# A change to a kernel

A Trainium2 kernel in Tile. Each change is traced through the code before it is run; then its result is given, and at the end why.

## The inputs

From the reference program:

~~~python
D_MODEL = 2048
BATCH = 1
SEQ = 512
DEPTH = 1
PLE_DIM = 256
A_HEADS = 16
A_KV_GROUPS = 4
A_REP = A_HEADS // A_KV_GROUPS
HEAD_DIM = 64
A_WIDTH = A_HEADS * HEAD_DIM
A_KV_WIDTH = A_KV_GROUPS * HEAD_DIM
CMP_LEN = 32
CMP_STRIDE = 16
CMP_RATIO = CMP_LEN // CMP_STRIDE
SEL_BLOCK = 64
SEL_TOP_N = 16
WINDOW = 512
Q_BLOCK = 128
FORCE_BONUS = 1000.0
B_WIDTH = D_MODEL // 2
B_GROUPS = 8
B_GROUP_DIM = B_WIDTH // B_GROUPS
B_CHUNK = 128
N_BRANCHES = 2
NEG = -1e30
EPS = 1e-6
IN_SPLITS = [A_WIDTH,
             6 * A_KV_WIDTH,
             3 * A_HEADS,
             A_WIDTH,
             2 * B_WIDTH,
             B_WIDTH,
             N_BRANCHES * D_MODEL]
IN_WIDTH = int(sum(IN_SPLITS))
SPLIT_IDX = [int(c) for c in np.cumsum(IN_SPLITS)[:-1]]
kernel_name = "hybrid_nsa_gmlp_gated_block"
_drawn_inputs = setup_inputs
def setup_inputs(seed: int = 0) -> dict:
    key = jax.random.key(seed)
    ks = jax.random.split(key, 24)
    f32 = jnp.float32
    nrm = lambda k, shape, sc: jax.random.normal(k, shape, f32) * sc
    L = DEPTH
    return {
        "x": nrm(ks[0], (BATCH, SEQ, D_MODEL), 1.0),
        "p": nrm(ks[1], (DEPTH, BATCH, SEQ, PLE_DIM), 1.0),
        "norm_g": 1.0 + nrm(ks[2], (L, D_MODEL), 0.05),
        "w_in": nrm(ks[3], (L, D_MODEL, IN_WIDTH), D_MODEL ** -0.5),
        "cmp_pe_k": nrm(ks[4], (L, CMP_LEN, HEAD_DIM), 0.1),
        "cmp_w1_k": nrm(ks[5], (L, CMP_LEN, HEAD_DIM, HEAD_DIM), (CMP_LEN * HEAD_DIM) ** -0.5),
        "cmp_w2_k": nrm(ks[6], (L, HEAD_DIM, HEAD_DIM), HEAD_DIM ** -0.5),
        "cmp_pe_v": nrm(ks[7], (L, CMP_LEN, HEAD_DIM), 0.1),
        "cmp_w1_v": nrm(ks[8], (L, CMP_LEN, HEAD_DIM, HEAD_DIM), (CMP_LEN * HEAD_DIM) ** -0.5),
        "cmp_w2_v": nrm(ks[9], (L, HEAD_DIM, HEAD_DIM), HEAD_DIM ** -0.5),
        "ln_v_g": 1.0 + nrm(ks[10], (L, B_WIDTH), 0.05),
        "ln_v_b": nrm(ks[11], (L, B_WIDTH), 0.02),
        "sgu_w": nrm(ks[12], (L, B_GROUPS, B_CHUNK, B_CHUNK), B_CHUNK ** -0.5),
        "sgu_b": 1.0 + nrm(ks[13], (L, B_GROUPS, B_CHUNK), 0.05),
        "w_up_a": nrm(ks[14], (L, A_WIDTH, D_MODEL), A_WIDTH ** -0.5),
        "w_up_b": nrm(ks[15], (L, B_WIDTH, D_MODEL), B_WIDTH ** -0.5),
        "w_out": nrm(ks[16], (L, D_MODEL, D_MODEL), D_MODEL ** -0.5),
        "w_ple": nrm(ks[17], (L, PLE_DIM, D_MODEL), PLE_DIM ** -0.5),
        "w_ple_gate": nrm(ks[18], (L, D_MODEL, D_MODEL), D_MODEL ** -0.5),
        "final_g": 1.0 + nrm(ks[19], (D_MODEL,), 0.05),
    }
def setup_inputs(seed=0):
    import zlib
    import numpy as np
    out = dict(_drawn_inputs(seed))
    spreads = {}
    factors = {'norm_g': 2.693,
     'cmp_pe_k': 8.0,
     'cmp_w1_k': 4.451,
     'cmp_w2_k': 4.421,
     'cmp_pe_v': 21.044,
     'ln_v_g': 8.0,
     'ln_v_b': 33.621,
     'sgu_b': 6.026}
    for name, (base, spread) in spreads.items():
        noise = np.random.default_rng([zlib.crc32(name.encode()), seed]).standard_normal(out[name].shape)
        drawn = base * np.exp(spread * noise) if base else spread * noise
        out[name] = __import__('jax').numpy.asarray(drawn.astype(out[name].dtype))
    for name, factor in factors.items():
        out[name] = (out[name] * factor).astype(out[name].dtype)
    return out
~~~

## The kernel

This version passes the check below. Parts that the changes do not touch are left out, as marked.

~~~python
import math
from collections import deque
from contextlib import ExitStack
from functools import partial
import numpy as np
import concourse.bass as bass
import concourse.tile as tile
from concourse import mybir
from concourse._compat import with_exitstack
from concourse.masks import make_identity
F32 = mybir.dt.float32
F32R = mybir.dt.float32r
# ... lines 13 to 17 left out
P = 128
S = 512
D = 2048
TT = S // P
# ... lines 22 to 24 left out
HD = 64
# ... lines 26 to 61 left out
def probe(nc, banks, w, f, ident):
    lo, up = slice(0, 64), slice(64, 128)
    rows = (lo, up)
# ... lines 65 to 67 left out
    def turns(n):
        for i in range(n):
            for b, h in zip((0, 1), rows):
                nc.tensor.transpose(banks[b][:, i * 64:i * 64 + 64], f[h, i * P:i * P + P], ident[h, h])
    def rows_64(n):
        for i in range(n):
            for b, h in zip((0, 1), rows):
# ... lines 75 to 84 left out
def kernel_body(ctx: ExitStack, tc: tile.TileContext, x, p, norm_g, w_in,
# ... lines 86 to 95 left out
    stream = ctx.enter_context(tc.tile_pool(name="stream", bufs=3))
# ... lines 97 to 146 left out
    def high(hi, src, scale=None):
# ... lines 148 to 151 left out
    def low(hi, lo, src, scale=None):
# ... lines 153 to 157 left out
    def split(hi, lo, src, scale=None, later=False):
# ... lines 159 to 167 left out
    last_sub, before, spots = [], [], {}
# ... lines 169 to 192 left out
    def add_job(job):
# ... lines 194 to 197 left out
        if job.kind == "S":
# ... lines 199 to 208 left out
            if job.reload:
                first = [("b11", 0), ("b12", 0)] + [(t, j) for j in range(1, half // 2) for t in ("b12", "b11")]
                for tag, j in first + [(t, j) for t in ("b22", "b11'", "b21") for j in range(half // 2)]:
# ... lines 212 to 237 left out
        first = 0
        while first < job.kt:
            n = min(job.per_load, job.kt - first)
            li = add_load("raw", weights(job, first, n, job.c0), n, job.cols)
            for k in range(first, first + n, job.per_sub):
                last_sub[li] = len(subs)
                subs.append((job, k, min(job.per_sub, first + n - k), (li, first)))
            first += n
    raw, parts = {}, {}
# ... lines 247 to 249 left out
    def load_to(i):
        while state["loads"] <= min(i, len(loads) - 1):
            tag, src, n, cols = loads[state["loads"]]
            if tag == "raw":
                t = stream.tile([P, n, cols], F32, tag="raw", name="raw")
# ... lines 255 to 319 left out
    def split_to(i, more=1, lows=True):
        while state["high"] < len(subs):
# ... lines 322 to 326 left out
            if job.kind == "S" and narrow(job, k):
                hi = [stream.tile([P, job.cols], F32R, tag="hi", name="hi", bufs=4) for _ in range(2)]
# ... lines 329 to 338 left out
            else:
                hi = stream.tile([P, n, job.cols], F32R, tag="hi", name="hi", bufs=4)
# ... lines 341 to 347 left out
        while state["low"] <= min(i, state["high"] - 1):
            job, k, n, ld = subs[state["low"]]
            pt = parts[state["low"]]
            if job.kind == "S" and narrow(job, k):
                pt[1] = [stream.tile([P, job.cols], F32R, tag="lo", name="lo") for _ in range(2)]
# ... lines 353 to 361 left out
            else:
                pt[1] = stream.tile([P, n, job.cols], F32R, tag="lo", name="lo")
# ... lines 364 to 380 left out
    def slow_one():
# ... lines 382 to 387 left out
    def pop():
        state["late"] += state["rate"]
        while state["late"] >= 1:
            state["late"] -= 1
            slow_one()
# ... lines 393 to 570 left out
    def parts_later(hi, lo, src, then=None, at=deferred):
        def second():
# ... lines 573 to 575 left out
        def first():
            high(hi, src)
            (lows_behind if at is behind else deferred).append(second)
        at.append(first)
    stores = {"6": [], "3": []}
    third = {}
    def h_chunk(c, temps, homes):
# ... lines 583 to 591 left out
        def put_7(src):
            o = [(stream if c == 3 else third["p"]).tile([P, 2, 256], F32R, tag=tag, name="h_" + tag, bufs=n if c == 3 else 1)
# ... lines 594 to 638 left out
    def turn_k(b, hf):
# ... lines 640 to 644 left out
        sl, rows = slice(256 * hf, 256 * hf + 256), (slice(0, 64), slice(64, 128))
        for a in range(2):
            for e in range(2):
                nc.scalar.copy(ob_h[rows[e], kk(b, 2 * a + e), sl], ps[rows[e], a * 256:a * 256 + 256])
        def lows():
            for a in range(2):
                for e in range(2):
                    g = kk(b, 2 * a + e)
                    nc.vector.tensor_tensor(out=ob_l[rows[e], g, sl], in0=ps[rows[e], a * 256:a * 256 + 256],
                                            in1=ob_h[rows[e], g, sl].bitcast(F32), op=ALU.subtract)
# ... lines 655 to 679 left out
    qs, held = {}, []
# ... lines 681 to 741 left out
    dram = ctx.enter_context(tc.tile_pool(name="dram", bufs=1, space=bass.MemoryType.DRAM))
# ... lines 743 to 780 left out
    u_dram, vn_dram, zb_dram = (dram.tile([S, 1024], F32, name=n) for n in ("u_d", "vn_d", "zb_d"))
    mix = {}
# ... lines 783 to 799 left out
    def evac_quad(final, place=None, tiles=True, then=None, negate=False):
        keep = {}
        def e(p, ps):
            if p in "156":
                tag, pool, bufs = {"1": ("s1", quad["pool"], 2), "5": ("hi", stream, 4), "6": ("lo", stream, 3)}[p]
# ... lines 805 to 835 left out
            else:
                for t in range(2):
# ... lines 838 to 840 left out
                    final(2 + t, 0, stream.tile([P, 512], F32, tag="hi", name="c21", bufs=4) if tiles else None, ps[t])
# ... lines 842 to 854 left out
    def final_u(t, c, o, src):
        nc.scalar.activation(o, src, AF.Gelu_apprx_tanh)
        later(lambda: nc.gpsimd.dma_start(u_dram[block(t, c)], o))
# ... lines 858 to 877 left out
    def final_zb(t, c, o, src):
        g = mix["pool"].tile([P, 512], F32, tag="v", name="g", bufs=2)
        nc.scalar.activation(g, src, AF.Tanh, scale=0.5)
        def rest():
            nc.vector.scalar_tensor_tensor(out=o, in0=g, scalar=1.0, in1=src, op0=ALU.add, op1=ALU.mult)
            nc.gpsimd.dma_start(zb_dram[block(t, c)], o)
# ... lines 884 to 942 left out
    def evac_out(p, ps):
        added = {"1": 0, "2": 0, "7": 2, "4": 2, "6": 2}.get(p)
        negated = {"1": 0, "7": 2, "5": 2, "3": 0}.get(p)
        for t in range(2 if negated is not None else 0):
            o = stream.tile([P, 512], F32, tag="hi", name="term", bufs=4)
# ... lines 948 to 999 left out
    def evac_wide(p, ps, cb):
        if p in "256":
            for t in range(2):
                tag, pool, n = ("s1", quad["pool"], 2) if p == "6" and cb else ("lo", stream, 3) if p == "6" else ("hi", stream, 4)
# ... lines 1004 to 1006 left out
        if p in "137":
# ... lines 1008 to 1010 left out
            if cb:
                background.extend([nothing] * (4 * (q == "a")) + finish_rows(q))
# ... lines 1013 to 1015 left out
    def finish_last(t, ps):
        x2, ple = (wide_rows(n)[:, t, :512] for n in ("xd", "pled"))
        sg = stream.tile([P, 512], F32, tag="hi", name="sg", bufs=4)
# ... lines 1019 to 1047 left out
    def end_row(ps):
        xd, ple = wide_rows("xd")[:, 0, 512:], wide_rows("pled")[:, 0, 512:]
        mean_to(2, 1)
        sg = stream.tile([P, 512], F32, tag="hi", name="sg", bufs=4)
# ... lines 1052 to 1056 left out
    def keep_half(ps):
        o = keeps["side"] = stream.tile([P, 512], F32, tag="lo", name="kept", bufs=3)
# ... lines 1059 to 1072 left out
    def last_halves(ps, cols):
        xc, xd = (wide_rows(n) for n in ("xc", "xd"))
        r2, r3 = rest[:, 2:3], rest[:, 3:4]
        sg = stream.tile([P, 512], F32, tag="hi", name="sg", bufs=4)[:, cols]
        if not cols.start:
            keeps["o"] = stream.tile([P, 512], F32, tag="lo", name="weighed", bufs=3)
# ... lines 1079 to 1105 left out
    with tc.tile_pool(name="xin", bufs=4, side="right") as xin:
# ... lines 1107 to 1196 left out
    def weight_sum(job, q, p, first, second):
# ... lines 1198 to 1203 left out
        return [lambda: nc.gpsimd.dma_start(o, of(first)),
                lambda: nc.gpsimd.dma_start(o, of(second), accum_op=ALU.add)]
    slow.extend(lambda r=slice(t * P, t * P + P): nc.gpsimd.dma_start(x2_dram[r, 512:1024], x[r, 512:1024]) for t in range(TT))
    summed = [j for j in jobs if j.sums]
    for group in (summed[0:2], summed[2:3], summed[3:4]):
        for p, first, second in (("5", "b12", "b11"), ("7", "b22", "b12"), ("6", "7", "b11"), ("4", "6", "b21")):
            chains = [weight_sum(job, q, p, first, second) for job in group for q in range(job.kt // 4)]
# ... lines 1211 to 1232 left out
    with tc.tile_pool(name="cmp", bufs=1) as cmp:
# ... lines 1234 to 1269 left out
        for n in range(2):
            src = b[:, n * NCMP:(n + 1) * NCMP].rearrange("p (s o e) -> p e o s", s=2, o=8)
            for e, rows in enumerate((slice(0, 64), slice(64, 128))):
                h, l = (tok[rows, :, n, i, 0, NCMP:] for i in range(2))
                high(h, src[rows, e])
                deferred.append(partial(low, h, l, src[rows, e]))
# ... lines 1276 to 1289 left out
        for n, (rows, other) in enumerate(sides):
            for m in range(8):
# ... lines 1292 to 1296 left out
                if m == 7:
                    nc.tensor.matmul(hid[n][:, :2 * width], wh, both, start=False, stop=True)
                    nc.scalar.copy(moved_b[rows], hid[n][other, :2 * width])
                    nc.scalar.copy(moved_a[rows], hid[n][rows, width:2 * width])
# ... lines 1301 to 1308 left out
        for n, (rows, _) in enumerate(sides):
            nc.vector.tensor_tensor(out=moved_a[rows], in0=hid[n][rows, :width], in1=moved_a[rows], op=ALU.add)
# ... lines 1311 to 1360 left out
    slots = []
# ... lines 1362 to 1434 left out
        lo = att.tile([P, S], F32R, tag="ptl", name="ptl", bufs=3)
        split(hi[:, :w], lo[:, :w], b[:, :w], later=True)
        moved[s, bi] = (hi, lo)
    def values(s, bi):
# ... lines 1439 to 1441 left out
        hi, lo = moved.pop((s, bi))
# ... lines 1443 to 1445 left out
        for e, (j, k) in enumerate(bl[bi]):
            w = vt[:, br[j], k, g]
            first = br[j] == 0 and bi == 0 and e == 0
            last = br[j] == 1 and bi == len(bl) - 1 and e == len(bl[bi]) - 1
            nc.tensor.matmul(o, w, hi[:, e * 256:e * 256 + 256], start=first, stop=False)
# ... lines 1451 to 1487 left out
    def cmp_parts(g):
        for r in range(4):
            rows, cols = slice(32 * r, 32 * r + 32), slice((r % 2) * HD, (r % 2) * HD + HD)
            h, l = (vcb[rows, j, cols] for j in (0, 1 + r // 2))
            nc.gpsimd.tensor_copy(h, vc[rows, g])
            nc.gpsimd.tensor_tensor(out=l, in0=vc[rows, g], in1=h.bitcast(F32), op=ALU.subtract)
# ... lines 1494 to 1597 left out
        for at, e in enumerate(events):
# ... lines 1599 to 1619 left out
    mix["pool"] = ph_mix.enter_context(tc.tile_pool(name="mix", bufs=1))
    tmp_pool.update(p=quad["pool"], n=3, tag="hs")
    load_next()
    wn, ws = ([mix["pool"].tile([P, 4, P], F32, tag=tags[i], name=n, bufs=2 if tags == "vv" else 1) for i in range(2)]
              for n, tags in (("wn", "vv"), ("ws", ("g0", "g1"))))
    tri = mix["pool"].tile([P, P], F32, tag="w", name="tri")
# ... lines 1626 to 1638 left out
    def put_steps(w, c, dst, scale, negated=False):
        def put(n, tags, places, sl=slice(0, 512)):
            def f():
                width = sl.stop - sl.start
                h = mix["pool"].tile([P, S], F32R, tag=tags[0], name="pt_" + tags[0], bufs=2 if tags[0] == "v" else 1)
                if len(tags) == 2:
                    l = mix["pool"].tile([P, S], F32R, tag=tags[1], name="pt_" + tags[1])
# ... lines 1646 to 1668 left out
    def oa_chunk(c):
        w = {}
        def load():
            for n, f in (("1", c), ("2", c + 4)):
                w[n] = mix["pool"].tile([P, S], F32, tag="v", name="oa_f", bufs=2)
                nc.gpsimd.dma_start(w[n], o32_dram[:, f])
        put, sums_13, sums_24 = put_steps(w, c, oa_dram, 0.5)
        return ([load] + 5 * [nothing] + [put("2", ("g0", "g1"), (5, 6))] + 3 * [nothing]
                + [put("1", ("g0",), (0,), lo_t), sums_13, sums_24, put("1", ("g1",), (2, 4)), nothing, put("2", ("g0",), (3, 1))])
    def nothing():
# ... lines 1679 to 1681 left out
    def merged_sums():
# ... lines 1683 to 1685 left out
        def parts(hi, lo, src, scale=None):
# ... lines 1687 to 1689 left out
            c = k // 2
            if c not in wholes:
                wholes[c] = ring(c, F32).rearrange("p h (a t) -> p h a t", a=2)
            nc.scalar.mul(wholes[c][:, :, k % 2], b.rearrange("p (h t) -> p h t", h=2), scale)
        def first(k, b, scale):
            o = wholes[(k - 8) // 2][:, 1, k % 2]
            deferred.append(lambda: nc.vector.scalar_tensor_tensor(out=o, in0=b[:, hi_t], scalar=scale, in1=o,
                                                                   op0=ALU.mult, op1=ALU.subtract))
        def third(c):
            _, _, a21, a11 = halves(c)
            thirds[c] = stream.tile([P, 2, 256], F32, tag="lo", name="third")
            sub(thirds[c], a11, a21)
        def second(c):
            _, _, s1, s2 = halves(c)
            add(s2, s2, s1)
        def fourth(c):
            _, k2, s4, s2 = halves(c)
            sub(s4, s2, act_h(k2, lo_t))
            sub(s4, s4, act_l(k2, lo_t))
        def parts_7(c):
            k1 = halves(c)[0]
            parts(act_h(k1, hi_t), act_l(k1, hi_t), thirds[c])
        def parts_of_sum(p, at, scale=None):
            def f(c):
                k1 = halves(c)[0]
                parts(sum_part(p, k1, lo_t), sum_part(p, k1, hi_t), halves(c)[at], scale)
            return f
        plan = [[] for _ in range(28)]
        for c in range(4):
            for f, piece in ((second, 9 + c),
                             (parts_of_sum("6", 3, -1.0), 10 + c), (parts_of_sum("5", 2), 14 + c), (fourth, 18 + c),
                             (parts_of_sum("3", 2), 20 + c)):
                plan[piece].append(partial(f, c))
        cs = (2, 3, 0, 1)
        sevens = [lambda n=n: [f(cs[n - i]) for i, f in ((1, parts_7), (0, third)) if 0 <= n - i < 4] for n in range(5)]
        return whole, first, sevens, [lambda fs=fs: [f() for f in fs] for fs in plan]
    def s4_chunk(c, new_sum=new_sum):
        k1, k2 = slice(2 * c, 2 * c + 2), slice(2 * c + 8, 2 * c + 10)
        w = {}
        def first():
            o = w["o"] = new_sum()
            sub(o, act_h(k2, lo_t), sum_part("6", k1, lo_t))
            sub(o, o, sum_part("6", k1, hi_t))
        def second():
            o = w["o"]
            add(o, o, act_l(k2, lo_t))
            parts_later(sum_part("3", k1, lo_t), sum_part("3", k1, hi_t), o)
        return [first, second]
    nc.gpsimd.memset(tri, 1.0)
    nc.gpsimd.affine_select(out=tri, in_=tri, pattern=[[1, P]], compare_op=ALU.is_ge, fill=0.0,
                            base=0, channel_multiplier=-1)
    state["pops"] = 1.33
    fill(20)
    b = bank("o", "ps_b")
    nc.tensor.transpose(b[:, :P], bn, ident)
    nc.vector.tensor_copy(sgu_bt, b[:, :8])
    fill(4)
    for hf in range(2):
        b = bank("o", "ps_w")
        for j in range(4):
            nc.tensor.transpose(b[:, j * P:j * P + P], wn[hf][:, j], ident)
        nc.vector.tensor_tensor(out=ws[hf], in0=b.rearrange("p (g t) -> p g t", g=4),
                                in1=tri.unsqueeze(1).to_broadcast([P, 4, P]), op=ALU.mult)
        nc.gpsimd.dma_start(ws_dram[:, 4 * hf:4 * hf + 4], ws[hf])
        fill(4)
    for c in range(4):
        background.extend(oa_chunk(c))
    finish("vn")
    state.update(rate=0.5, step=0)
    fill(4 * 22)
    state["rate"] = 0
    assert not background
    finish("zb")
    assert not background
    def aggregate():
        for t in range(TT):
            nc.vector.bn_aggr(mv[:, t], bst[:, t])
        nc.scalar.activation(sd, mv[:, :, 1], AF.Sqrt, bias=eps_t)
        nc.vector.reciprocal(sd, sd)
        nc.vector.scalar_tensor_tensor(out=shift, in0=mv[:, :, 0], scalar=-1.0, in1=sd, op0=ALU.mult, op1=ALU.mult)
    def group(g, both):
        w = {}
        cols = slice(g * P, g * P + P)
        def grab(name, src, tag, bufs):
            w[name] = mix["pool"].tile([P, TT, P], F32, tag=tag, name="mix_" + name, bufs=bufs)
            nc.gpsimd.dma_start(w[name], src[:, cols].rearrange("(t p) c -> p t c", p=P))
        def first():
# ... lines 1777 to 1786 stand in the diff
            nc.scalar.copy(w["h"], w["v"])
            w["l"] = stream.tile([P, TT, P], F32R, tag="hi", name="mix_l", bufs=4)
            nc.vector.tensor_tensor(out=w["l"], in0=w["v"], in1=w["h"].bitcast(F32), op=ALU.subtract)
        def normal():
            for t in range(TT):
                nc.scalar.activation(w["v"][:, t], w["v"][:, t], AF.Identity, scale=sd[:, t:t + 1], bias=shift[:, t:t + 1])
        def affine():
            w["p"] = stream.tile([P, 2, P], F32R, tag="hi", name="mix_p", bufs=4)
            nc.scalar.copy(w["p"][:, 0], w["w"])
            for i, op in enumerate((ALU.mult, ALU.add)):
                nc.vector.tensor_tensor(out=w["v"], in0=w["v"], in1=w["n"][:, i].unsqueeze(1).to_broadcast([P, TT, P]), op=op)
            nc.vector.tensor_tensor(out=w["p"][:, 1], in0=w["w"], in1=w["p"][:, 0].bitcast(F32), op=ALU.subtract)
        def spatial():
            b = bank(quad["spare"], "ps_sv")
            for n, (i, v) in enumerate(((0, "h"), (0, "l"), (1, "h"))):
                nc.tensor.matmul(b, w["p"][:, i], w[v].rearrange("p t c -> p (t c)"), start=n == 0, stop=n == 2)
            def gate():
                u, z = (w[n].rearrange("p t c -> p (t c)") for n in "uz")
                nc.vector.scalar_tensor_tensor(out=u, in0=b, scalar=sgu_bt[:, g:g + 1], in1=u, op0=ALU.add, op1=ALU.mult)
                nc.vector.tensor_tensor(out=u, in0=u, in1=z, op=ALU.mult)
            deferred.append(gate)
        def turn():
            b = bank(quad["spare"], "ps_ob")
            for t in range(TT):
                nc.tensor.transpose(b[:, t * P:t * P + P], w["u"][:, t], ident)
            def keep():
                if g < 4:
                    o = both["1"] = stream.tile([P, S], F32, tag="lo", name="ob_f", bufs=3)
                else:
# ... lines 1816 to 1822 stand in the diff
        put, sums_13, sums_24 = put_steps(both, c, ob_dram, None, negated=True)
        def sums_put():
            sums_24()
            put("1", ("g0",), (2, 4))()
        return (group(c, both) + group(c + 4, both) + [nothing, put("2", ("g0", "g1"), (5, 6)), nothing, nothing,
                put("1", ("v",), (0,), lo_t), sums_13, sums_put, nothing, put("2", ("g1",), (3, 1)), nothing])
    background.append(aggregate)
    for c in range(4):
        background.extend(group_pair(c))
    state["pops"] = 1.42
    state["rate"] = 0
    for q in range(3):
        finish(f"m{q}")
    fill(4 * 8)
    def load_slot(slot, src, i, t):
        t = t.rearrange("p a s -> p (a s)").rearrange("p (h k s) -> p h k s", h=2, k=4)
        nc.gpsimd.dma_start(t, src[:, i])
        slot["1563724"[i]] = t
    load_oa, load_ob = partial(load_slot, oa_slot, oa_dram), partial(load_slot, ob_slot, ob_dram)
    for i in range(2):
        load_oa(i, ob_h[:, 4 * i:4 * i + 4])
    fill(4 * 8)
    for i in range(2):
        load_oa(2 + i, ob_l[:, 4 * i:4 * i + 4])
    for i in range(2):
        load_oa(4 + i, new_s4(i))
    finish("m3")
    assert not background and not slow
    ph_mix.close()
    xp = ctx.enter_context(tc.tile_pool(name="xp", bufs=1, side="right"))
    def new_x(dtype=F32):
        t = xp.tile([P, 4, S], dtype, tag="x", name="x")
        return t
    load_oa(6, new_x(F32R))
    load_gate_a(0)
    fill(4 * 4)
    load_gate_a(1)
    finish("ua0")
    assert not slow
    slow.extend(gate_slow)
    state.update(late=0, rate=0.4)
    def gates_a(cgs):
        background.extend(lambda cg=cg, t=t: gate_a(cg, t) for cg in cgs for t in range(TT))
    state["pops"] = 1
    gates_a((0, 1))
    load_gate_a(2)
    fill(4 * 4)
    for i in range(2):
        load_ob(i, ob_h[:, 4 * i:4 * i + 4])
    load_gate_a(3)
    fill(4 * 4)
    for i in range(2):
        load_ob(2 + i, ob_l[:, 4 * i:4 * i + 4])
    state["rate"] = 0
    fill(4 * 2)
    load_ob(4, new_s4(0))
    finish("ua1")
    assert not background
    load_ob(5, new_s4(1))
    gates_a((2, 3))
    fill(4)
    load_ob(6, new_x(F32R))
    fill(6)
    load_gate_b(1)
    fill(8)
    load_gate_b(0)
    def turn_merged(i, banks, fills, each):
        fills = list(fills)
        for cg in (2 * i + 1, 2 * i):
            src, scale = parts_of["h"][cg], -0.5 if cg % 2 else 0.5
            if cg % 2:
                dest = [new_part(q, cg - j) for j, q in enumerate("ll")]
            for j in (0, 2):
                pair = [bank(banks[2 - cg % 2 * 2 + j // 2], "ps_m") for e in range(2)]
                for e, b in enumerate(pair):
                    for t in range(TT):
                        c = (j + e) * P
                        nc.tensor.transpose(b[:, t * P:t * P + P], src[:, t, c:c + P], ident)
                k = 4 * cg + j
                if cg % 2:
# ... lines 1903 to 1924 left out
    whole, first, sevens, plan = merged_sums()
# ... lines 1926 to 1932 left out
    def load_x(cg, t, src=x):
# ... lines 1934 to 1957 left out
    def third_sum(c):
        a = whole[0, c]
        o = stream.tile([P, 2, 256], F32, tag="lo", name="third", bufs=3)
# ... lines 1961 to 1964 left out
        hi, lo = (stream.tile([P, 2, 256], F32R, tag=tag, name="third", bufs=n) for tag, n in (("hi", 4), ("lo", 3)))
# ... lines 1966 to 1980 left out
        a = whole[0, c]
        o = a[:, :, hi_t]
        nc.vector.scalar_tensor_tensor(out=o, in0=o, scalar=-1.0, in1=a[:, :, lo_t], op0=ALU.mult, op1=ALU.subtract)
        parts_at("6", c, o)
    def sum_3(c):
        o = whole[0, c][:, :, hi_t]
        nc.vector.scalar_tensor_tensor(out=o, in0=o, scalar=-1.0, in1=whole[1, c][:, :, lo_t], op0=ALU.mult, op1=ALU.subtract)
        parts_at("3", c, o)
    def tasks(f, *cs):
        background.extend(partial(f, c) for c in cs)
    load_x(0, new_x())
    background.extend(plan)
    fill(4)
    turn_merged(1, "oggg", (4, 12, 7, 1), first)
    finish("wo0")
    assert not background
    fill(8)
    state.update(pops=1, between=True)
    turn_x2(0, "gg", (4, 4))
    load_x(1, new_x(), x2_dram)
    tasks(third_sum, 0, 1)
    fill(4 * 5)
    turn_x2(1, "gg", (4, 4))
    load_x(2, new_x())
    homes["5", 0], homes["6", 0] = ob_h[:, 0:4], ob_h[:, 4:8]
    for f in (sum_5, sum_6):
        tasks(f, 0, 1)
    fill(4 * 6)
    load_x(3, new_s4(1, F32))
    homes["3", 0] = new_s4(0)
    homes["2", 0], homes["4", 0] = ob_l[:, 0:4], ob_l[:, 4:8]
    for f in (sum_3, other_parts):
        tasks(f, 0, 1)
    fill(4 * 4)
    homes["1", 0], homes["1", 1] = new_part("h", 0), new_part("l", 0)
    tasks(first_parts, 0, 1)
    fill(4 * 2)
    assert not background
    store_x2(2)
    turn_x2(2, "gg", (4, 4))
    tasks(first_parts, 2, 3)
    finish("wo2")
    def load_rows(q, tag, t):
        top, half = quads[q]
        row_tiles[tag + q] = t
        for i in range(2):
            r, c = slice((2 * top + i) * P, (2 * top + i) * P + P), slice(1024 * half, 1024 * half + 1024)
            nc.gpsimd.dma_start(wide_rows(tag + q)[:, i], (x2_dram if tag == "x" else spill)[r, c])
    def last_quarter():
        store_x2(3)
        def each(j, pair):
            for i, b in enumerate(pair):
                for p, t in (("2", lo_t), ("4", hi_t)):
                    v = home(p, 1)
                    split(v[:, 0, j + i], v[:, 1, j + i], b[:, t], later=True)
        turn_x2(3, "os", (4, 4), each)
    def tail_parts(pair):
        pg.tails.extend((ob_h[:, 2 * j:2 * j + 2], ring(j, F32R)) for j in pair)
        ld = subs[-1][3]
        background.extend(lambda j=j: parts_later(*pg.tails[j], raw[ld["b12", 2 * j + 1]]) for j in pair)
    def open_spot(tag, *tiles):
        for t in tiles:
            spots.setdefault(tag, deque()).extend(t[:, i:i + 2] for i in range(0, t.shape[1], 2))
        load_next()
    def at_unit(n):
        if n == 0:
            open_spot("x", new_x())
        if n == 2:
            homes["2", 1], homes["4", 1] = place("h1", F32R), place("l1", F32R)
            homes["5", 1], homes["6", 1] = place("h2", F32R), place("l2", F32R)
            homes["3", 1], homes["7", 1] = place("h3", F32R), place("l3", F32R)
            last_quarter()
            return 2
        if n == 5:
            open_spot("x", new_s4(1, F32))
            for f in (third_sum, sum_5, sum_6, sum_3):
                tasks(f, 2, 3)
            homes["7", 0] = ob_l[:, 0:4]
            for i in range(2):
                nc.gpsimd.dma_start(home("7", 0)[:, i], s3x_dram[:, i, 0:4])
# ... lines 2061 to 2070 stand in the diff
            load_rows("a", "ple", place("l0", F32))
        if n == 24:
            fg = f_tiles["fg"] = place("h1", F32).rearrange("p a s -> p (a s)")
            nc.gpsimd.dma_start(fg, bass.AP(tensor=final_g.tensor, offset=final_g.offset, ap=[[0, P], [1, D]]))
        if n == 26:
            row_tiles["sgb"] = place("h2", F32)
        if n in (28, 30):
            weigh_rows("a", n // 2 % 2)
        if n == 31:
            load_rows("b", "ple", place("l0", F32))
        if n in (32, 35, 41, 44):
            tail_parts(((n - 30) // 4,))
        if n in (32, 34):
            open_spot("c", ring(2 + n // 34, F32))
        if n == 36:
            load_rows("b", "x", new_s4(0, F32))
        if n == 38:
            open_spot("c", ob_h[:, 4:8].bitcast(F32))
        if n == 41:
            load_rows("c", "x", place("h3", F32))
        if n == 43:
            load_rows("c", "ple", place("l2", F32))
        if n == 45:
            load_rows("d", "x", place("l0", F32))
            row_tiles["sgc"] = place("h2", F32)
        if n == 48:
            load_rows("d", "ple", place("l3", F32))
            put_row(0, 1)
        if n == 49:
            put_row(0, 0)
        if n == 51:
            put_row(1, 0)
            background.append(partial(put_row, 1, 1))
        return 1
    n = 0
    while n < 52:
        step = at_unit(n)
        fill(4 if step == 1 else 0)
        n += step
    background.extend([nothing, partial(weigh_rows, "d", 0, slice(512)), partial(weigh_rows, "d", 1, slice(512)), nothing, squares_c[0], nothing, partial(weigh_rows, "c", 0)])
    finish("pg")
    probe(nc, [bank(b, "ps_z") for b in "ot"], ob_h, f_tiles["fg"], ident)
    ph_q.close()
    ph_r.close()
_INS = ["x", "p", "norm_g", "w_in", "cmp_pe_k", "cmp_w1_k", "cmp_w2_k", "cmp_pe_v", "cmp_w1_v", "cmp_w2_v",
        "ln_v_g", "ln_v_b", "sgu_w", "sgu_b", "w_up_a", "w_up_b", "w_out", "w_ple", "w_ple_gate", "final_g"]
_OUTS = [((1, 512, 2048), "float32")]
def kernel(**inputs):
    import concourse.bacc as _bacc
    from concourse.bass_utils import run_bass_kernel_spmd as _run
    nc = _bacc.Bacc("TRN2", target_bir_lowering=False, num_devices=1)
    arrays, args = {}, []
    for name in _INS:
        a = np.ascontiguousarray(inputs[name])
        arrays[f"in_{name}_dram"] = a
        args.append(nc.dram_tensor(f"in_{name}_dram", a.shape, mybir.dt.from_np(a.dtype), kind="ExternalInput").ap())
    for i, (shape, dtype) in enumerate(_OUTS):
        dt = mybir.dt.from_np(np.dtype(dtype))
        args.append(nc.dram_tensor(f"out_{i}_dram", shape, dt, kind="ExternalOutput").ap())
    with tile.TileContext(nc) as tc:
        kernel_body(tc, *args)
    r = _run(nc, [arrays], core_ids=[0])
    return r.results[0]["out_0_dram"]
~~~

## The check

Each version is built for the chip and then run in the instruction-level simulator with its race detector on. The run must end, and the outputs must be finite and agree with the reference within bounds. A version can fail by a data race, a semaphore race, a deadlock, NaN or inf, wrong values, a read of memory that it has not written, or a refusal by the build. The simulator fills memory that was never written with NaN and refuses most reads of bytes that still belong to an earlier tile. Tile gives a tile its slot at its first write; tiles of one tag take their slots in the order in which the code first writes them, while other ready work may be reordered; a deadlock over slots is found when the kernel is built.

## Change 1, to the kernel above

~~~diff
--- before.py
+++ after.py
@@ -1777,10 +1777,11 @@
             w["w"] = mix["pool"].tile([P, P], F32, tag="w", name="mix_w")
             nc.gpsimd.dma_start(w["w"], ws_dram[:, g])
             grab("v", vn_dram, "v", 2)
+            grab("u", u_dram, "g0", 1)
+        def rows():
             w["n"] = mix["pool"].tile([P, 2, P], F32, tag="g1", name="mix_n")
             for i, src in enumerate((ln_g, ln_b)):
                 nc.gpsimd.dma_start(w["n"][:, i], bass.AP(tensor=src.tensor, offset=src.offset + g * P, ap=[[0, P], [1, P]]))
-            grab("u", u_dram, "g0", 1)
         def second():
             grab("z", zb_dram, "g1", 1)
             w["h"] = mix["pool"].tile([P, TT, P], F32R, tag="v", name="mix_h", bufs=2)
@@ -1816,7 +1817,7 @@
                     o = both["2"] = mix["pool"].tile([P, S], F32, tag="v", name="ob_f", bufs=2)
                 nc.scalar.mul(o, b, 0.5)
             deferred.append(keep)
-        return [first, slow_one, nothing, slow_one, normal, nothing, affine, second,
+        return [first, slow_one, rows, slow_one, normal, nothing, affine, second,
                 slow_one, nothing if g < 4 else slow_one, spatial, slow_one, nothing, turn]
     def group_pair(c):
         both = {}
@@ -2061,10 +2062,10 @@
         if n == 8:
             open_spot("T", place("h0", F32))
         if n == 11:
-            load_rows("a", "x", new_x())
             open_spot("T", new_s4(1, F32))
         if n == 14:
             assert not background
+            load_rows("a", "x", new_x())
             open_spot("a", *(ring(i, F32) for i in range(4)))
             row_tiles["sga"] = place("h1", F32)
         if n == 16:
~~~

### Trace

1. The hunks in order.
 - `first`: the load of `u` (pool mix, tag "g0", one buffer, [128,4,128] F32) stays in `first`. The tile `w["n"]` (tag "g1", [128,2,128]) and its two row loads go to a new function `rows`.
 - The returned list: entry 2, formerly `nothing`, is now `rows`.
 - `at_unit`: `load_rows("a", "x", new_x())` (pool xp, tag "x", one buffer) goes from n == 11 to n == 14, after the assert and before `open_spot("a", ...)`.

2. Does `w["n"]` exist before it is read? The list is first(0), slow_one(1), rows(2), slow_one(3), normal(4), nothing(5), affine(6), second(7). The only reader is `affine`, through `w["n"][:, i]`. Entry 2 writes both i = 0 and i = 1, 2 x 128 columns on 128 partitions, so the whole tile is filled. `normal` reads only `w["v"]`, `sd` and `shift`. The name `rows` is local to `group` and takes no argument; nothing else printed in `group` uses that name. The list keeps 14 entries, so every later piece pops on the same turn.

3. Is the order of first writes within "g1" kept? For one group it is n (entry 2), then z (entry 7, `grab("z", ..., "g1", 1)`). Before n, for g = 0, stands `put("1", ("g1",), (2, 4))` of `oa_chunk(3)`; for g = c + 4 it is z of group c; for the next pair it is `put("2", ("g1",), (3, 1))`. Moving n two pieces later crosses only a `slow_one`. The body of `slow_one` is left out, but its printed items are DMAs on DRAM weights or x; the assignment of `o` in `weight_sum` is left out too. No printed slow item takes "g1".

4. Could u at "g0" ahead of n form a slot cycle? Take g = 4 after g = 0. The slot of "g0" holds u of group 0, whose last readers are the four transposes in `turn` (entry 13), traced before `first` of group 4. These need the `gate` writes and a PSUM bank, neither of which needs n or v of group 4. The old z in "g1" is last read in `gate`, also earlier. So the DMA of u waits only on earlier work, and n behind it on the gpsimd queue waits only on earlier work. At the start of pair c + 1 the old holder of "g0" is the tile of `put("1", ("g0",), (2, 4))` in `sums_put`, three pieces back; its body is left out, yet u was already loaded in `first`, so its position against that put has not moved.

5. Values: with n written later, can v or u be read wrongly? `affine` depends on n's DMA through the tile's read-after-write edge. The Trainium skill says a DMA's data has landed only at the full semaphore count; Tile makes that wait. The source address uses g, a parameter of `group`, so no loop variable binds late.

6. Second place. Who holds tag "x"? At n == 0, `open_spot("x", new_x())` hands the tile to the weight loads in [:, i:i+2] pieces. At n == 11 the old code took the next one. Between 11 and 14 the printed branches make no other `new_x()`, and after 14 none at all, so the sequence of the tag stays spot, then rows "a". Loads into the old spot are traced no later than before; a write of the new tile at 14 comes after its readers, as it did at 11.

7. Does anything read rows "xa" before 14? `weigh_rows("a", ...)` comes at n = 28 and 30. `row_tiles["sga"]` is set at 14 and the ple rows of "a" at 16, so the set of "a" was incomplete before 16 anyway. `evac_wide` for q = "a" has left-out lines, but its closing `finish_rows` needs those same tiles.

8. Is the DRAM source unchanged? `x2_dram` rows are stored by `store_x2`, the last call at n = 2 in `last_quarter`, and in columns 512:1024 by the `slow` DMAs from x and the accumulating DMAs of `evac_out`, all traced earlier. No store is traced between 11 and 14, so the load reads the same bytes.

9. Does the DMA queue deadlock? At 11, `open_spot("T", new_s4(1, F32))` calls `load_next()` without the row load ahead of it; its slot wait is on the "x" spot pieces opened at n == 5, as before. At 14 the row load precedes `open_spot("a", ...)` and waits on splits of weights already loaded. `load_rows` appends nothing to `background`, so the assert is untouched. Three fills of 4 units pass before it; 14 units remain until 28.

10. Space: no tile grows and no tag gains a buffer. Operands are the same DMAs on the same queue.

11. The riskiest new access is the row load into tag "x" at n == 14, closed by its first printed reader at `if n in (28, 30)`. The later n is closed by `affine` at entry 6 behind `rows` at entry 2. The forecast is a pass, with leftover risk in the left-out bodies of `slow_one` and `evac_wide`.

Verdict before the run: it passes the check (chance of passing: 90 in 100).

### Result

The version passed the check. It also gave the right result on a Trainium2 chip.

## Why change 1 passed

A near version deadlocked:

~~~text
DeadlockException: Deadlock detected!
Tile raw_7749 (needed by I-7750, InstDMACopy from kernel.py::265) is waiting for a slot of tag 'raw' (without tag= or offset=, a tile's tag is its name) of pool 'stream' (bufs=3); all of that tag's slots are held by raw_7515, raw_7568, raw_7609.
Tile keep6_7650 (needed by I-7652, InstTensorCopy from kernel.py::807) is waiting for a slot of tag 'lo' of pool 'stream' (bufs=3); all of that tag's slots are held by keep6_7649, mix_z_7547, ob_f_7561.
If the tiles on a line above must be live at the same time, raise bufs= for their tag or give some of them another tag.
  line 2130, in kernel: with tile.TileContext(nc) as tc:
~~~

From that version to this one:

~~~diff
--- before.py
+++ after.py
@@ -1771,6 +1771,6 @@
         w = {}
         cols = slice(g * P, g * P + P)
-        def grab(name, src, tag, bufs, pool=None):
-            w[name] = (pool or mix["pool"]).tile([P, TT, P], F32, tag=tag, name="mix_" + name, bufs=bufs)
+        def grab(name, src, tag, bufs):
+            w[name] = mix["pool"].tile([P, TT, P], F32, tag=tag, name="mix_" + name, bufs=bufs)
             nc.gpsimd.dma_start(w[name], src[:, cols].rearrange("(t p) c -> p t c", p=P))
         def first():
@@ -1778,10 +1778,11 @@
             nc.gpsimd.dma_start(w["w"], ws_dram[:, g])
             grab("v", vn_dram, "v", 2)
+            grab("u", u_dram, "g0", 1)
+        def rows():
             w["n"] = mix["pool"].tile([P, 2, P], F32, tag="g1", name="mix_n")
             for i, src in enumerate((ln_g, ln_b)):
                 nc.gpsimd.dma_start(w["n"][:, i], bass.AP(tensor=src.tensor, offset=src.offset + g * P, ap=[[0, P], [1, P]]))
-            grab("u", u_dram, "g0", 1)
-            grab("z", zb_dram, "lo", 3, stream)
         def second():
+            grab("z", zb_dram, "g1", 1)
             w["h"] = mix["pool"].tile([P, TT, P], F32R, tag="v", name="mix_h", bufs=2)
             nc.scalar.copy(w["h"], w["v"])
@@ -1817,5 +1818,5 @@
                 nc.scalar.mul(o, b, 0.5)
             deferred.append(keep)
-        return [first, slow_one, nothing, slow_one, normal, nothing, affine, second,
+        return [first, slow_one, rows, slow_one, normal, nothing, affine, second,
                 slow_one, nothing if g < 4 else slow_one, spatial, slow_one, nothing, turn]
     def group_pair(c):
~~~

The easiest place to break was the home of the `z` tile. `group` now runs `grab("z", zb_dram, "g1", 1)` in `second`, after `affine` has made the last reads of `w["n"]`, so one "g1" slot serves both in turn and `z` takes no slot of `stream`.

The near version took `z` by `grab("z", zb_dram, "lo", 3, stream)` in `first`. Its message lists `mix_z_7547`, `ob_f_7561` and `keep6_7649` as the three holders of 'lo', with `keep6_7650` waiting. `ob_f` of a group with g < 4 stays in "lo" until the pair's puts, and `z` stays until `gate`. Two `keep6` tiles plus those two make four live tiles for three slots. The 'raw' wait probably follows from the same stall; the message does not print that link.

`rows` fills `w["n"]` at entry 2 and `affine` reads it at entry 6. The row load into tag "x" at n == 14 keeps the tag's order, and its first printed reader is at n == 28. The deciding rule, that a tile waits while all slots of its tag are held, comes from the message.

The trace in hindsight. The forecast was right. Steps 2 to 4 decided it: entry 2 before entry 6, and the holders of "g1" and "g0" in turn. Step 4 is false in one count, "three pieces back": after `sums_put` come `nothing`, `put("2", ("g1",), (3, 1))` and `nothing`, so `first` of the next pair is four pieces after it. The conclusion stands.

Step 3 rested on the left-out body of `slow_one`, and step 7 guessed at what `finish_rows` needs; the pass settles both for this version. The trace never weighed the "lo" tag, which this version spares and on which the near one stalled.

To carry over. When a load is moved or given another pool tag, list every tile of that tag live at once, kept results such as `ob_f` and `keep6` included, against its bufs. Check also that the new first write follows the last read of the tile that held the slot.
